# A change to a kernel

A Trainium2 kernel in raw Bass. Each change is traced through the code before it is run; then its result is given, and at the end why.

## The inputs

From the reference program:

~~~python
D_MODEL = 2048
BATCH = 1
SEQ = 256
DEPTH = 1
HEAD_DIM = 64
MOBA_HEADS = 16
MOBA_BLOCK = 256
MOBA_TOPK = 3
MOBA_Q_CHUNK = 128
SWA_Q_HEADS = 16
SWA_KV_HEADS = 4
SWA_WINDOW = 128
SWA_BLOCK = 128
N_GROUPS = 4
EXPERTS_PER_GROUP = 8
N_EXPERTS = N_GROUPS * EXPERTS_PER_GROUP
EXPERT_TOP_K = 2
D_EXPERT = D_MODEL // 4
MOE_BLOCK = 128
RMS_EPS = 1e-6
MOBA_W = MOBA_HEADS * HEAD_DIM
SWA_Q_W = SWA_Q_HEADS * HEAD_DIM
SWA_KV_W = SWA_KV_HEADS * HEAD_DIM
IN_SIZES = [MOBA_W, MOBA_W, MOBA_W, SWA_Q_W, SWA_KV_W, SWA_KV_W, D_MODEL, D_MODEL]
IN_COLS = sum(IN_SIZES)
kernel_name = "hybrid_moba_swa_sink_hiermoe_block"
_drawn_inputs = setup_inputs
def setup_inputs(seed: int = 0) -> dict:
    key = jax.random.key(seed)
    ks = jax.random.split(key, 20)
    L, D = DEPTH, D_MODEL
    f32 = jnp.float32
    nrm = lambda k, shape, fan_in: jax.random.normal(k, shape, f32) * fan_in ** -0.5
    gain = lambda k: 1.0 + 0.05 * jax.random.normal(k, (L, D), f32)
    return {
        "x": jax.random.normal(ks[0], (BATCH, SEQ, D), f32),
        "c": jax.random.normal(ks[1], (BATCH, D), f32),
        "w_ada": 0.5 * nrm(ks[2], (L, D, 6 * D), D),
        "b_ada": 0.02 * jax.random.normal(ks[3], (L, 6 * D), f32),
        "g_pre_mix": gain(ks[4]),
        "g_post_mix": gain(ks[5]),
        "w_in": nrm(ks[6], (L, D, IN_COLS), D),
        "swa_sinks": 0.5 * jax.random.normal(ks[7], (L, SWA_Q_HEADS), f32),
        "w_o_moba": nrm(ks[8], (L, MOBA_W, D), MOBA_W),
        "w_o_swa": nrm(ks[9], (L, SWA_Q_W, D), SWA_Q_W),
        "w_out": nrm(ks[10], (L, D, D), D),
        "g_pre_ffn": gain(ks[11]),
        "g_post_ffn": gain(ks[12]),
        "w_router_group": nrm(ks[13], (L, D, N_GROUPS), D),
        "b_router_group": 0.01 * jax.random.normal(ks[14], (L, N_GROUPS), f32),
        "w_router_expert": nrm(ks[15], (L, D, N_EXPERTS), D),
        "b_router_expert": 0.01 * jax.random.normal(ks[16], (L, N_EXPERTS), f32),
        "w_gate": nrm(ks[17], (L, N_EXPERTS, D, D_EXPERT), D),
        "w_up": nrm(ks[18], (L, N_EXPERTS, D, D_EXPERT), D),
        "w_down": nrm(ks[19], (L, N_EXPERTS, D_EXPERT, D), D_EXPERT),
    }
def setup_inputs(seed=0):
    import zlib
    import numpy as np
    out = dict(_drawn_inputs(seed))
    spreads = {}
    factors = {'g_post_ffn': 4.168}
    for name, (base, spread) in spreads.items():
        noise = np.random.default_rng([zlib.crc32(name.encode()), seed]).standard_normal(out[name].shape)
        drawn = base * np.exp(spread * noise) if base else spread * noise
        out[name] = __import__('jax').numpy.asarray(drawn.astype(out[name].dtype))
    for name, factor in factors.items():
        out[name] = (out[name] * factor).astype(out[name].dtype)
    return out
~~~

## The kernel

This version passes the check below. Parts that the changes do not touch are left out, as marked.

~~~python
import concourse.bass as bass
from concourse import mybir
F32 = mybir.dt.float32
F32R = mybir.dt.float32r
I32 = mybir.dt.int32
ALU = mybir.AluOpType
ACT = mybir.ActivationFunctionType
AX = mybir.AxisListType
P = 128
D = 2048
T = 256
TT = T // P
KB = D // P
NB = 512
DB = D // NB
# ... lines 16 to 20 left out
GROUPS, PER_GROUP = 4, 8
E = GROUPS * PER_GROUP
FE = 512
CAP = 64
# ... lines 25 to 33 left out
def decoder_block(nc, x, c, w_ada, b_ada, g_pre_mix, g_post_mix, w_in, swa_sinks, w_o_moba, w_o_swa, w_out,
                  g_pre_ffn, g_post_ffn, w_router_group, b_router_group, w_router_expert, b_router_expert,
                  w_gate, w_up, w_down, out):
    base = 16512
    def place(name, shape, dtype, at):
        return nc.alloc_sbuf_tensor_at(name, shape, dtype, offset=base + at)
    RING, V, XRES, SM = 0, 131072, 186368, 202752
    ring = place("ring", [P, 8, SLOT], F32, RING)
    xres = place("xres", [P, TT, D], F32, XRES)
    U0 = 65536
    hT_hi = place("hT_hi", [P, KB, T], F32R, U0)
    hT_lo = place("hT_lo", [P, KB, T], F32R, U0 + 16384)
    w_hi = place("w_hi", [P, SPLITS, NB], F32R, U0 + 32768)
    w_lo = place("w_lo", [P, SPLITS, NB], F32R, U0 + 40960)
    gates = place("gates", [P, TT, 2 * D], F32, U0 + 49152)
    gateA, gateB = gates[:, :, 0:D], gates[:, :, D:2 * D]
    xn = place("xn", [P, TT, KB, P], F32, U0 + 49152)
    qz = place("qz", [P, 2, 2, T], F32, XRES)
# ... lines 52 to 58 left out
    qk = place("qk", [P, 24, T], F32, V + 16384)
    vA = place("vA", [P, TT, HEADS * HD], F32, V + 40960)
    kB = place("kB", [P, KV, T], F32, V + 49152)
    vB = place("vB", [P, TT, KV * HD], F32, V + 53248)
    xnT = place("xnT", [P, KB, T], F32, V)
    yp = place("yp", [P, TT, KB, P], F32, V + 16384)
    y2 = place("y2", [P, TT, D], F32, V + 16384)
# ... lines 66 to 74 stand in the diff
    ye = place("ye", [P, D], F32, V + 40960)
    pick = place("pick", [P, TT, 2, CAP], F32, V + 49152)
    send = place("send", [P, T], F32, V + 50176)
    act = place("act", [P, 2, T], F32, V + 51200)
    actT = place("actT", [P, 2, 2, P], F32, V + 53248)
    mb = place("mb", [P, NB], F32, SM)
# ... lines 81 to 85 left out
    ident = place("ident", [P, P], F32, SM + 7680)
    msum_flat = place("msum", [P, 6 * KB], F32, SM + 8192)
    msum = msum_flat[:, :].rearrange("p (v k) -> p v k", k=KB)
    badac_flat = place("badac", [P, 6 * KB], F32, SM + 8576)
    badac = badac_flat[:, :].rearrange("p (v k) -> p v k", k=KB)
    gains_flat = place("gains", [P, 4 * KB], F32, SM + 8960)
    gains = gains_flat[:, :].rearrange("p (v k) -> p v k", k=KB)
# ... lines 93 to 98 stand in the diff
    nslope = place("nslope", [P, HEADS + 2], F32, SM + 9824)
    sink = place("sink", [P, HEADS], F32, SM + 9920)
    sel = place("sel", [P, 1], F32, SM + 10048)
    nsink = place("nsink", [P, HEADS], F32, SM + 9984)
    iota = place("iota", [P, T], F32, SM)
    wtok = place("wtok", [P, TT, 36], F32, SM + 1024)
    rank = place("rank", [P, TT, 34], F32, SM + 1312)
    wr = place("wr", [P, KB, 36], F32, SM + 1600)
    rbias = place("rbias", [P, 36], F32, SM + 3904)
    lg = place("lg", [P, TT, 36], F32, SM + 4064)
# ... lines 109 to 116 left out
    slot = place("slot", [P, 36], F32, SM + 5536)
    wsel = place("wsel", [P, 2], F32, SM + 5824)
    desc = place("desc", [P, E], F32, SM + 5696)
    upper = place("upper", [P, P], F32, SM + 6144)
    ones = place("ones", [P, P], F32, SM + 6656)
# ... lines 122 to 127 stand in the diff
    cmpj = place("cmpj", [P, 8, E], F32, V + 40960)
    eidf = place("eidf", [P, 8], F32, SM + 7552)
    bank = [nc.alloc_psum_tensor(f"bank{i}", [P, NB], F32) for i in range(8)]
    mod_rows = nc.dram_tensor("mod_rows", [4, D], F32, kind="Internal").ap()
    ada_v = w_ada[0].rearrange("(p h k) n -> p h k n", p=P, h=2)
# ... lines 133 to 142 left out
    def sem(name):
        return nc.alloc_semaphore(name)
    loaded = [sem(f"slot{s}_loaded") for s in range(8)]
    x_loaded, sink_loaded, rows_loaded, c_loaded, x_again = map(sem, (
        "x_loaded", "sink_loaded", "rows_loaded", "c_loaded", "x_again"))
    rows_T, cols_ready, vecs_T, vecs_rowed = map(sem, ("rows_T", "cols_ready", "vecs_T", "vecs_rowed"))
    c_sig, cond_ready, const_ready = map(sem, ("c_sig", "cond_ready", "const_ready"))
    ssq_done, inv_ready, rstd_ready = map(sem, ("ssq_done", "inv_ready", "rstd_ready"))
    xn_ready, xT_done, xT_evac = map(sem, ("xn_ready", "xT_done", "xT_evac"))
# ... lines 152 to 159 stand in the diff
        "pt_done", "pt_evac", "pv_done", "o_scaled", "ot_done", "ot_evac"))
# ... lines 161 to 168 stand in the diff
    acc_zero, picked, slots_done, slots_evac, got_done, got_evac = map(sem, (
        "acc_zero", "picked", "slots_done", "slots_evac", "got_done", "got_evac"))
    gu_half, sig_done, act_ready, aT_done, aT_evac = map(sem, (
        "gu_half", "sig_done", "act_ready", "aT_done", "aT_evac"))
    y_done, y_evac, send_ready, comb_done, comb_added = map(sem, (
        "y_done", "y_evac", "send_ready", "comb_done", "comb_added"))
    ov_go, ov_pick, ov_got, ov_in, ov_gu, ov_sig, ov_act, ov_aT, ov_aTe, ov_y, ov_ye, ov_comb = (
        sem(f"over_{n}") for n in ("go", "pick", "got", "in", "gu", "sig", "act", "aT", "aTe", "y", "ye", "comb"))
    acc_final, fin_ready, stored = sem("acc_final"), sem("fin_ready"), sem("stored")
# ... lines 178 to 180 left out
    C_GATES, C_O = 50, 82
    U_BLOCKS = 2 * KB
    U_GATES = U_BLOCKS + 7 * KB
    U_IN_END = U_GATES + 8 * KB
# ... lines 185 to 190 stand in the diff
        return ORDER[m % 8], m // 8 + 1
    def front(c):
        return c % 4, 16 * (c // 4 + 1)
    block = nc.Block()
    block.__enter__()
    @block.sync
    def _(sp):
# ... lines 198 to 202 left out
        def cols(v, hf, at):
            return v[:, hf, :, bass.ds(at, NB)]
        sp.dma_start(xres[:, :, :], x_v).then_inc(x_loaded, 16)
        for n in range(C_BLOCKS):
# ... lines 207 to 213 left out
            if part < 4:
                load(n % 4, cols(ada_v, part % 2, (part // 2) * D + q * NB))
            else:
                sp.dma_start(ring[:, n % 4, :].rearrange("p (k n) -> p k n", k=4),
                             in_q[:, q, :, COL_QA:COL_QA + 2 * NB]).then_inc(loaded[n % 4], 16)
        def in_block(n, col, sa, ada_to, split_to, last_split=True):
# ... lines 220 to 233 left out
        for b0, n, col in ((1, 1, COL_KA + NB), (2, 2, COL_QB), (4, 2, COL_VA)):
# ... lines 235 to 256 left out
        for n in range(16):
# ... lines 258 to 260 left out
            else:
                sp.wait_ge(split_ready, U_IN_END + 8 * (n - 3))
# ... lines 263 to 277 left out
        def expert_step(i, first):
            for m in range(24):
# ... lines 280 to 286 left out
                elif m < 6:
                    sp.wait_ge(split_used, U_END + CREDIT)
# ... lines 289 to 305 left out
        for t in range(TT):
            sp.wait_ge(fin_ready, t + 1)
            sp.dma_start(out_t[t], xres[:, t, :]).then_inc(stored, 16)
        sp.wait_ge(stored, 16 * TT)
    @block.gpsimd
    def _(pool):
# ... lines 312 to 332 left out
        pool.dma_start(sink[:, :], swa_sinks[0:1, :].broadcast_to([P, HEADS])).then_inc(sink_loaded, 16)
# ... lines 334 to 348 left out
        pool.dma_start(mod_rows.rearrange("v (k p) -> (v k) p", p=P), vrow[:, :]).then_inc(rows_stored, 16)
        pool.wait_ge(o_scaled, 17)
        pool.wait_ge(ot_evac, 17)
        pool.dma_start(xres[:, :, :], x_v).then_inc(x_again, 16)
        nc.gpsimd.iota(iota[:, :], pattern=[[1, T]], base=0, channel_multiplier=0,
# ... lines 354 to 358 left out
        nc.gpsimd.memset(ones[:, :], 1.0)
        nc.gpsimd.memset(upper[:, :], 1.0)
        pool.drain()
        for t in range(TT):
            nc.gpsimd.iota(wtok[:, t, 34:35], pattern=[[0, 1]], base=t * P, channel_multiplier=1,
                           allow_small_or_imprecise_dtypes=True)
# ... lines 365 to 373 stand in the diff
        for nb in range(DB):
            pool.wait_ge(gated, nb + 1)
            for t in range(TT):
                nc.gpsimd.tensor_tensor(
                    yp[:, t, nb * 4:(nb + 1) * 4, :],
                    gateA[:, t, nb * NB:(nb + 1) * NB].rearrange("p (k q) -> p k q", k=4),
                    gateB[:, t, nb * NB:(nb + 1) * NB].rearrange("p (k q) -> p k q", k=4), ALU.add)\
# ... lines 381 to 389 stand in the diff
    @block.scalar
    def _(sc_e):
        a = nc.scalar
        a_copy = lambda o, i_: a.activation(o, i_, ACT.Copy)
        def squares(n, src, buf):
            for t in range(TT):
                last = a.activation(buf, src[:, t, :], ACT.Square, accum_out=ssq[:, n, t:t + 1])
                sc_e.drain()
            last = sc_e.drain().then_inc(ssq_done, 1)
            sc_e.wait_ge(inv_ready, n + 1)
            a.activation(rstd[:, n, :], inv[:, n, :], ACT.Sqrt).then_inc(rstd_ready, 1)
# ... lines 401 to 408 left out
        squares(0, xres, gateA[:, 0, :])
        def ada_out(m):
            sc_e.wait_ge(ada_half, m * 2 + 2)
            sc_e.wait_ge(col_done, m + 1)
            a_copy(mb[:, :], bank[2][:, :]).then_inc(ada_evac, 1)
        def col_out(m, n):
            sc_e.wait_ge(col_done, m + 2)
            a_copy(msum_flat[:, bass.ds(n * 4, 4)], bank[2][:, 0:4]).then_inc(col_evac, 1)
        sc_e.sem_inc(col_evac, 1)
        for q in range(QUARTERS):
# ... lines 419 to 422 left out
            for k in range(4 * q, 4 * q + 4):
                if k % 4 == 0:
                    sc_e.wait_ge(xT_evac, 8)
                a.activation(xnT[:, k, :], xnT[:, k, :], ACT.Identity, bias=msum[:, 0, k:k + 1],
                             scale=colA[:, k:k + 1]).then_inc(xnT_mod, 1)
        def block_out(u_end, dst, banks=(0, 1), func=ACT.Copy):
            sc_e.wait_ge(split_used, u_end + CREDIT)
# ... lines 430 to 432 left out
        for n in range(2):
            block_out(U_BLOCKS, lambda t: qk[:, 4 * n + 2 * t:4 * n + 2 * t + 2, :].rearrange("p a t -> p (a t)"),
                      banks=((0, 1), (3, 4))[n])
# ... lines 436 to 447 left out
        sc_e.wait_ge(split_used, U_GATES + CREDIT)
# ... lines 449 to 452 left out
        a_copy(vB[:, :, :], bank[1][:, :].rearrange("p (t n) -> p t n", t=TT)).then_inc(block_evac, 1)
# ... lines 454 to 458 left out
        def exps(R, r, i):
# ... lines 460 to 462 left out
            for hh in range(2):
                for t, cut in ((0, t0), (1, t1)):
                    last = a.activation(sc[:, b, hh, cut], sc[:, b, hh, cut], ACT.Exp, scale=0.125,
                                        bias=nm[:, b, hh, t:t + 1], accum_out=den[:, b, hh, t:t + 1])
                if b == 1:
                    head = i * 4 + ((r // 2) * 2 + hh)
                    a.activation(esink[:, b, hh, :], nm[:, b, hh, :], ACT.Exp,
                                        bias=sink[:, bass.ds(head, 1)])
            sc_e.drain().then_inc(exped, 1)
        def pt_out(R, hh):
            sc_e.wait_ge(pt_done, R * 2 + (hh + 3))
            sc_e.wait_ge(pv_done, R * 2 + hh)
            a_copy(pT[:, hh, :], bank[5][:, 0:3 * P]).then_inc(pt_evac, 1)
        def ot_out(R, r, i):
            blk = i * 2 + (r // 2 + (0 if r % 2 == 0 else 16))
            sc_e.wait_ge(ot_done, R + 2)
            a_copy(qk[:, bass.ds(blk, 1), :].rearrange("p a t -> p (a t)"), bank[7][:, 0:T]).then_inc(ot_evac, 1)
        exps(0, 0, 0)
        with sc_e.Fori(0, 4) as i:
            for r in range(4):
# ... lines 483 to 491 left out
                if r % 2 == 1:
                    sc_e.wait_ge(split_used, i * 32 + (U_GATES + 16 * (r // 2 + 1) + CREDIT))
                    for t in range(TT):
                        last = a.activation(gates[:, t, bass.ds(i * 2 * NB + (r // 2) * NB, NB)], bank[t][:, :],
                                            ACT.Copy)
                    last.then_inc(block_evac, 1)
        sc_e.wait_ge(vecs_T, 1)
        a_copy(vrow[:, :], bank[2][0:4 * KB, 0:P]).then_inc(vecs_rowed, 1)
        sc_e.wait_ge(block_evac, 17)
        for nb in range(DB):
            for t in range(TT):
                cut = gates[:, t, :].rearrange("p (m n) -> p m n", m=2)[:, :, nb * NB:(nb + 1) * NB]
                last = a.activation(cut, cut, ACT.Sigmoid)
            last.then_inc(gate_ready, 1)
        for g in range(8):
            t, kq = g // 4, g % 4
            sc_e.wait_ge(yT_done, g + 1)
            a_copy(hT_hi[:, 4 * kq:4 * kq + 4, t * P:(t + 1) * P],
                   bank[g % 4][:, :].rearrange("p (k q) -> p k q", k=4)).then_inc(yT_hi, 1)
# ... lines 511 to 537 stand in the diff
                sc_e.wait_ge(aT_done, r + 1)
                a.activation(act[:, e, :], bank[e][:, 0:T], ACT.Sigmoid).then_inc(sig_done, 1)
            gather_out(r + 1)
            sc_e.wait_ge(aT_done, r + 2)
            a_copy(actT[:, :, :, :].rearrange("p e c s -> p (e c s)"), bank[2][:, :]).then_inc(aT_evac, 1)
            for nb in range(DB):
                sc_e.wait_ge(y_done, r * 4 + (nb + 1))
                sc_e.wait_ge(comb_done, r * 8 + (2 * nb + 2))
                a_copy(ye[:, nb * NB:(nb + 1) * NB], bank[3 + nb % 2][:, :]).then_inc(y_evac, 1)
        with sc_e.Fori(0, E // 4) as i:
            for x2 in range(2):
                pair(i * 2 + x2)
        sc_e.wait_ge(tables_ready, 2)
        n_over = sc_e.value_load(whole[0:1, 8:9], min_val=0, max_val=MAX_OVER)
        with sc_e.If(n_over > 0):
# ... lines 553 to 561 stand in the diff
                sc_e.wait_ge(ov_aT, j + 1)
                a_copy(actT[:, 0, :, :].rearrange("p c s -> p (c s)"), bank[2][:, 0:T]).then_inc(ov_aTe, 1)
                sc_e.wait_ge(ov_y, j + 1)
                for nb in range(DB):
                    last = a_copy(ye[0:CAP, nb * NB:(nb + 1) * NB], bank[3 + nb][0:CAP, :])
                last.then_inc(ov_ye, 1)
        sc_e.wait_ge(acc_final, 1)
        squares(3, acc, dump[:, :])
    @block.tensor
    def _(pe):
        mm, tr = nc.tensor.matmul, nc.tensor.transpose
        pe.sem_inc(split_used, CREDIT)
# ... lines 574 to 580 left out
        def ada(m, at):
            pe.wait_ge(col_evac, m + 1)
            for hf, (s, count) in enumerate(at):
                pe.wait_ge(loaded[s], count)
                for kk in range(8):
                    k = hf * 8 + kk
                    g = kk % 4
                    last = mm(bank[2][32 * g:32 * g + 32, :], condb[:, k, :], ring[:, s, kk * NB:(kk + 1) * NB],
                              start=(k < 4), stop=(k >= 12))
                last.then_inc(ada_half, 1)
        def col(m):
            pe.wait_ge(ada_evac, m + 1)
            for q in range(4):
                last = mm(bank[2][:, q:q + 1], mb[:, q * P:(q + 1) * P], sel[:, :], start=True, stop=True)
            last.then_inc(col_done, 1)
        def split_mm(o_of, hi, lo, k, b, start, stop):
            for t in range(TT):
                cut = slice(t * P, (t + 1) * P)
# ... lines 599 to 601 left out
            last.then_inc(split_used, 1)
        def split_mm_T(outs, k, b, start, stop):
            for blk in range(4):
                o = outs[blk // 2][:, (blk % 2) * T:(blk % 2 + 1) * T]
                cut = slice(blk * P, (blk + 1) * P)
# ... lines 607 to 610 left out
            last.then_inc(split_used, 1)
# ... lines 612 to 614 left out
        tr(bank[7][:, P:P + 4 * KB], grow[:, :], ident[0:4 * KB, 0:4 * KB]).then_inc(rows_T, 1)
        pe.wait_ge(cond_ready, 1)
        for q in range(QUARTERS):
            for part in range(2):
                ada(2 * q + part, [front(5 * q + 2 * part), front(5 * q + 2 * part + 1)])
                if q == 0 and part == 0:
                    for g in range(8):
                        t, kq = g // 4, g % 4
# ... lines 623 to 654 left out
        for k in range(KB):
# ... lines 656 to 659 left out
            for blk in range(2):
                o = bank[0][:, blk * T:(blk + 1) * T]
                cut = slice(blk * P, (blk + 1) * P)
# ... lines 663 to 665 left out
            for t in range(TT):
                o = bank[1][:, t * T:(t + 1) * T]
                cut = slice(t * P, (t + 1) * P)
# ... lines 669 to 671 left out
            last.then_inc(split_used, 1)
# ... lines 673 to 675 left out
        def scores(R, r, i):
# ... lines 677 to 679 left out
            for hh in range(2):
                o = bank[SB[hh]]
                q0, q1 = qz[:, b, hh, 0:P], qz[:, b, hh, P:T]
                if b == 0:
                    kk = i * 2 + (8 + r // 2)
# ... lines 685 to 724 left out
        with pe.Fori(0, 4) as i:
            for half in range(2):
# ... lines 727 to 731 left out
                for w in range(2):
# ... lines 733 to 742 left out
                    if w == 0:
                        col(m)
# ... lines 745 to 747 left out
        pe.wait_ge(vecs_ready, 1)
        pe.wait_ge(col_evac, ADA_BLOCKS + 1)
        tr(bank[2][0:4 * KB, 0:P], vecs[:, :, :].rearrange("p v k -> p (v k)"), ident[:, :]).then_inc(vecs_T, 1)
# ... lines 751 to 753 left out
        for nb in range(DB):
            if nb >= 2:
                pe.wait_ge(gated, nb - 1)
            for m in range(2):
                pe.wait_ge(oT_split, m + 1)
                outs = bank[4 * (nb % 2) + 2 * m:4 * (nb % 2) + 2 * m + 2]
                for kk in range(8):
                    pe.wait_ge(split_ready, U_IN_END + nb * 16 + m * 8 + kk + 1)
                    b = kk % SPLITS
                    split_mm(lambda t: outs[t][:, :], hT_hi, hT_lo, m * 8 + kk, b, kk == 0, kk == 7)
        pe.wait_ge(y_added, DB * TT)
        pe.wait_ge(gated, DB)
        for g in range(8):
            t, kq = g // 4, g % 4
            if g >= 4:
                pe.wait_ge(yT_ready, g - 3)
            for q in range(4):
                last = tr(bank[g % 4][:, q * P:(q + 1) * P], yp[:, t, 4 * kq + q, :], ident[:, :])
# ... lines 772 to 798 stand in the diff
        pe.wait_ge(rconst_ready, 1)
        mm(bank[5][:, 0:E], upper[:, :], em[:, 0, :], start=True, stop=True)
        mm(bank[5][:, E:2 * E], ones[:, :], em[:, 0, :], start=True, stop=False)
        mm(bank[5][:, E:2 * E], upper[:, :], em[:, 1, :], start=False, stop=True)
        mm(bank[5][:, 2 * E:3 * E], ones[:, :], em[:, 0, :], start=True, stop=False)
        mm(bank[5][:, 2 * E:3 * E], ones[:, :], em[:, 1, :], start=False, stop=True).then_inc(rank_done, 1)
        def gather(r1, first=False):
            pe.wait_ge(picked, r1 + 1)
            if not first:
                pe.wait_ge(got_evac, r1 * 4)
            for t in range(TT):
                last = mm(bank[7][:, 0:36], pick[:, t, :, :].rearrange("p e s -> p (e s)"), wtok[:, t, :],
# ... lines 811 to 823 stand in the diff
        gather(0, first=True)
        def uses(s, i3, more):
            return i3 * 48 + 16 * (FRONT_USES[s] + more)
        def gate_up(slots, o, got):
            for hf in range(2):
# ... lines 829 to 832 left out
                for kk in range(8):
                    k = hf * 8 + kk
                    for g in range(2):
                        last = mm(o[CAP * g:CAP * g + CAP, :].rearrange("p (m n) -> p m n", m=2), got(k),
                                  both[:, :, kk, g * T:(g + 1) * T], start=(k == 0), stop=(k == KB - 1))
                yield last
        def pair(r, i, x2):
            for e in range(2):
                pe.wait_ge(act_ready, r * 2 + (e + 1))
                if e == 0:
                    pe.wait_ge(got_evac, r * 4 + 4)
                sl = [(e_chunk(12 * x2 + 4 * e + q)[0],
                       uses(e_chunk(12 * x2 + 4 * e + q)[0], i, e_chunk(12 * x2 + 4 * e + q)[1])) for q in range(4)]
                for last in gate_up(sl, bank[e], lambda k: xeT[:, k, CAP * e:CAP * e + CAP]):
                    last.then_inc(gu_half, 1)
            gather(r + 1)
            for e in range(2):
# ... lines 850 to 852 left out
                for cb in range(2):
                    last = tr(bank[2][:, (2 * e + cb) * P:(2 * e + cb + 1) * P], act[:, e, cb * P:(cb + 1) * P],
# ... lines 855 to 889 left out
        with pe.If(n_over > 0):
            pe.wait_ge(got_evac, 4 * (E // 2 + 1))
            with pe.Fori(0, n_over) as j:
# ... lines 893 to 895 left out
                for k in range(KB):
                    for t in range(TT):
                        last = mm(bank[5 + k // 8][:, (k % 8) * CAP:(k % 8 + 1) * CAP], h[:, t, k, :],
# ... lines 899 to 903 left out
                for last in gate_up(sl, bank[0], lambda k: xeT[:, k, 0:CAP]):
# ... lines 905 to 907 left out
                for cb in range(2):
                    last = tr(bank[2][:, cb * P:(cb + 1) * P], act[:, 0, cb * P:(cb + 1) * P], ident[:, :])
# ... lines 910 to 913 left out
                for nb in range(DB):
                    for g in range(2):
                        for cb in range(2):
                            last = mm(bank[3 + nb][0:CAP, :], actT[:, 0, cb, CAP * g:CAP * g + CAP],
                                      ring[:, ORDER[4 + g], cb * D + nb * NB:cb * D + (nb + 1) * NB],
# ... lines 919 to 921 left out
                for nb in range(DB):
                    for t in range(TT):
                        last = mm(bank[2 * nb + t][:, :], send[0:CAP, t * P:(t + 1) * P],
                                  ye[0:CAP, nb * NB:(nb + 1) * NB], start=True, stop=True)
                last.then_inc(ov_comb, 1)
# ... lines 927 to 934 stand in the diff
            dve.wait_ge(rstd_ready, n + 1)
        dve.sem_inc(biased, 1)
        dve.sem_inc(o_scaled, 1)
        dve.sem_inc(act_ready, 2)
        dve.sem_inc(comb_added, 2)
        dve.wait_ge(const_ready, 1)
        v.tensor_reduce(sel[:, :], ident[:, 0:97:32], AX.X, ALU.add)
        dve.wait_ge(c_sig, 1)
        v.tensor_tensor(cc[:, 2, :], cc[:, 0, :], cc[:, 1, :], ALU.mult)
        dve.drain()
        v.tensor_copy(condb[:, :, :], cc[:, 2, :].unsqueeze(2).broadcast_to([P, KB, 32])).then_inc(cond_ready, 1)
# ... lines 946 to 952 stand in the diff
        for g in range(8):
            t, kq = g // 4, g % 4
            dve.wait_ge(xT_done, g + 1)
            v.tensor_copy(xnT[:, 4 * kq:4 * kq + 4, t * P:(t + 1) * P],
                          bank[5 + g % 2][:, :].rearrange("p (k q) -> p k q", k=4)).then_inc(xT_evac, 1)
        def split_steps(s, count, u, k0=0, k1=8):
            if k0 == 0:
                dve.wait_ge(loaded[s], count)
            hi_of = lambda k: w_hi[:, k % SPLITS, :]
            for k in range(k0, k1 + 1):
                if k < k1:
                    dve.wait_ge(split_used, u + (k + 1))
                    v.tensor_copy(hi_of(k), ring[:, s, k * NB:(k + 1) * NB]).then_inc(hi_done, 1)
                if k > k0:
                    dve.wait_ge(hi_done, u + k)
                    v.tensor_tensor(w_lo[:, (k - 1) % SPLITS, :], ring[:, s, (k - 1) * NB:k * NB],
                                    hi_of(k - 1).bitcast(F32), ALU.subtract).then_inc(split_ready, 1)
        for q in range(QUARTERS):
            cut = slice(4 * q, 4 * q + 4)
            dve.wait_ge(col_evac, 2 * q + 3)
            v.tensor_tensor(msum[:, 0:2, cut], msum[:, 0:2, cut], badac[:, 0:2, cut], ALU.add)
            dve.drain()
            v.scalar_tensor_tensor(colA[:, cut], msum[:, 1, cut], 1.0, gains[:, 0, cut], ALU.add, ALU.mult)\
                .then_inc(colA_ready, 1)
            dve.wait_ge(xnT_mod, 4 * (q + 1))
            v.tensor_copy(hT_hi[:, cut, :], xnT[:, cut, :])
            dve.drain()
            v.tensor_tensor(hT_lo[:, cut, :], xnT[:, cut, :], hT_hi[:, cut, :].bitcast(F32), ALU.subtract)\
                .then_inc(hT_ready, 1)
            split_steps(*front(5 * q + 4), 8 * q)
# ... lines 983 to 992 left out
        def bias_max(R, r, i):
# ... lines 994 to 1007 left out
            if b == 0:
                v.tensor_scalar(nm[:, b, :, :], mx[:, b, :, :], -0.125, None, ALU.mult).then_inc(nm_ready, 1)
# ... lines 1010 to 1042 left out
        for n, m, g in ((0, 2, 1), (3, 5, 3)):
            v.tensor_tensor(vecs[:, n, :], msum[:, m, :], gains[:, g, :], ALU.mult)
        v.tensor_copy(vecs[:, 1, :], msum[:, 3, :])
        v.scalar_tensor_tensor(vecs[:, 2, :], msum[:, 4, :], 1.0, gains[:, 2, :], ALU.add, ALU.mult)
        dve.drain().then_inc(vecs_ready, 1)
        dve.wait_ge(ot_evac, 17)
        dve.wait_ge(split_used, U_IN_END + CREDIT)
        for m in range(2):
            src = qk[:, 16 * m:16 * m + 8, :]
            cut = slice(8 * m, 8 * m + 8)
            v.tensor_copy(hT_hi[:, cut, :], src)
            dve.drain()
            v.tensor_tensor(hT_lo[:, cut, :], src, hT_hi[:, cut, :].bitcast(F32), ALU.subtract).then_inc(oT_split, 1)
        def gate_out(nb):
            dve.wait_ge(gate_ready, nb + 1)
            dve.wait_ge(split_used, U_IN_END + 16 * (nb + 1) + CREDIT)
            for m, gt in ((0, gateA), (1, gateB)):
                for t in range(TT):
                    cut = gt[:, t, nb * NB:(nb + 1) * NB]
                    last = v.tensor_tensor(cut, cut, bank[4 * (nb % 2) + 2 * m + t][:, :], ALU.mult)
            last.then_inc(gated, 1)
        for n in range(8):
            split_steps(*front(C_O + n), U_IN_END + 8 * n, 0, 4)
            if n % 2 == 0 and n > 0:
                gate_out(n // 2 - 1)
            split_steps(*front(C_O + n), U_IN_END + 8 * n, 4, 8)
        gate_out(DB - 1)
        for g in range(8):
            t, kq = g // 4, g % 4
            dve.wait_ge(yT_hi, g + 1)
# ... lines 1073 to 1096 stand in the diff
            v.tensor_tensor(tmp, vals, wide(top, n), ALU.is_equal)
            dve.drain()
            v.tensor_tensor(tmp, tmp, order.unsqueeze(1).broadcast_to([P, TT, n]), ALU.mult)
            dve.drain()
            v.tensor_reduce(m3[:, 3, :], tmp, AX.X, ALU.max)
            dve.drain()
            v.tensor_tensor(hot, tmp, wide(m3[:, 3, :], n), ALU.is_equal)
# ... lines 1104 to 1111 stand in the diff
        v.tensor_tensor(ex[:, :, 0:GROUPS], lg[:, :, 0:GROUPS], wide(m3[:, 0, :], GROUPS), ALU.subtract)
        first_of(goh[:, :, :], lg[:, :, 0:GROUPS], m3[:, 0, :], desc[:, 0:GROUPS], tg[:, :, :], GROUPS)
        v.tensor_scalar(tg[:, :, :], goh[:, :, :], -1.0, 1e30, ALU.add, ALU.mult)
        dve.drain()
        for t in range(TT):
            v.tensor_tensor(em[:, t, :].rearrange("p (g e) -> p g e", g=GROUPS),
                            lg[:, t, GROUPS:36].rearrange("p (g e) -> p g e", g=GROUPS),
                            tg[:, t, :].unsqueeze(2).broadcast_to([P, GROUPS, PER_GROUP]), ALU.add)
        dve.drain()
        v.tensor_reduce(m3[:, 1, :], em[:, :, :], AX.X, ALU.max)
        dve.drain()
        first_of(oh1[:, :, :], em[:, :, :], m3[:, 1, :], desc[:, :], te[:, :, :], E)
        v.scalar_tensor_tensor(em[:, :, :], oh1[:, :, :], -3e30, em[:, :, :], ALU.mult, ALU.add)
        dve.drain()
        v.tensor_reduce(m3[:, 2, :], em[:, :, :], AX.X, ALU.max)
# ... lines 1127 to 1130 left out
        v.tensor_tensor(em[:, :, :], oh1[:, :, :], oh2[:, :, :], ALU.add)
        dve.drain().then_inc(hot_ready, 1)
        dve.wait_ge(ex_done, 1)
        v.tensor_reduce(m3[:, 0, :], ex[:, :, 0:GROUPS], AX.X, ALU.add)
        dve.drain()
        v.scalar_tensor_tensor(m3[:, 0, :], ex[:, :, 4], 1.0, m3[:, 0, :], ALU.add, ALU.mult)
# ... lines 1137 to 1139 left out
        v.tensor_tensor(m3[:, 2, :], m3[:, 1, :], ex[:, :, 4], ALU.mult)
        v.tensor_tensor(oh1[:, :, :], oh1[:, :, :], wide(m3[:, 1, :], E), ALU.mult)
# ... lines 1142 to 1151 left out
        def pick_pair(r1, first=False):
            if not first:
                dve.wait_ge(got_done, r1 * 4)
# ... lines 1155 to 1160 left out
        pick_pair(0, first=True)
# ... lines 1162 to 1189 left out
        def pair(r):
# ... lines 1191 to 1199 left out
            for e in range(2):
# ... lines 1201 to 1203 left out
                v.tensor_tensor(act[:, e, :], act[:, e, :], bank[e][:, T:2 * T], ALU.mult).then_inc(act_ready, 1)
            for nb in range(DB):
                for t in range(TT):
                    dve.wait_ge(comb_done, r * 8 + (nb * 2 + t + 9))
                    cut = acc[:, t, nb * NB:(nb + 1) * NB]
                    v.tensor_tensor(cut, cut, bank[5 + t][:, :], ALU.add).then_inc(comb_added, 1)
# ... lines 1210 to 1216 left out
        with dve.If(n_over > 0):
            dve.wait_ge(got_done, 4 * (E // 2 + 1))
            with dve.Fori(0, n_over) as j:
                v.tensor_scalar(te[:, :, :], over[:, :, :], -0.5, None, ALU.is_gt)
                v.tensor_scalar(oh1[:, :, :], over[:, :, :], CAP - 0.5, None, ALU.is_lt)
                dve.drain()
                v.tensor_tensor(te[:, :, :], te[:, :, :], oh1[:, :, :], ALU.mult)
                dve.drain()
                v.scalar_tensor_tensor(oh1[:, :, :], over[:, :, :], 1.0, te[:, :, :], ALU.add, ALU.mult)
                v.tensor_tensor(oh2[:, :, :], wtok[:, :, 0:E], te[:, :, :], ALU.mult)
                dve.drain()
                v.tensor_reduce(rover[:, :], oh1[:, :, :], AX.X, ALU.add)
                v.tensor_reduce(tover[:, :, 0], oh2[:, :, :], AX.X, ALU.add)
                v.tensor_copy(tover[:, :, 1], wtok[:, :, 34])
                v.tensor_scalar(over[:, :, :], over[:, :, :], -float(CAP), None, ALU.add)
                dve.drain()
                v.tensor_scalar(rover[:, :], rover[:, :], -1.0, None, ALU.add)
                dve.drain()
                for t in range(TT):
                    last = v.tensor_scalar(pick[:, t, 0, :], iota[:, 0:CAP], rover[:, t:t + 1], None, ALU.is_equal)
                last.then_inc(ov_pick, 1)
                dve.wait_ge(ov_in, j + 1)
                v.tensor_scalar(send[0:CAP, :], iota[0:CAP, :], slot[0:CAP, 1:2], slot[0:CAP, 0:1],
                                ALU.is_equal, ALU.mult)
                dve.wait_ge(ov_sig, j + 1)
                v.tensor_tensor(act[:, 0, :], act[:, 0, :], bank[0][:, 0:T], ALU.mult)
                dve.drain()
                v.tensor_tensor(act[:, 0, :], act[:, 0, :], bank[0][:, T:2 * T], ALU.mult).then_inc(ov_act, 1)
                dve.wait_ge(ov_comb, j + 1)
                for nb in range(DB):
                    for t in range(TT):
                        cut = acc[:, t, nb * NB:(nb + 1) * NB]
# ... lines 1249 to 1255 stand in the diff
            dve.drain()
            v.tensor_tensor(xres[:, t, :], xres[:, t, :], acc[:, t, :], ALU.add).then_inc(fin_ready, 1)
    block.__exit__(None, None, None)
_INS = ["x", "c", "w_ada", "b_ada", "g_pre_mix", "g_post_mix", "w_in", "swa_sinks", "w_o_moba", "w_o_swa", "w_out",
        "g_pre_ffn", "g_post_ffn", "w_router_group", "b_router_group", "w_router_expert", "b_router_expert",
        "w_gate", "w_up", "w_down"]
def kernel(**inputs):
# ... lines 1263 to 1272 left out
    out = nc.dram_tensor("out_0", (1, T, D), F32, kind="ExternalOutput").ap()
# ... lines 1274 to 1276 left out
~~~

## The check

Each version is built for the chip and then run in the instruction-level simulator with its race detector on. The run must end, and the outputs must be finite and agree with the reference within bounds. A version can fail by a data race, a semaphore race, a deadlock, NaN or inf, wrong values, a read of memory that it has not written, or a refusal by the build. The simulator fills memory that was never written with NaN and refuses most reads of bytes that still belong to an earlier tile.

## Change 1, to the kernel above

~~~diff
--- before.py
+++ after.py
@@ -66,9 +66,8 @@
     h = place("h", [P, TT, KB, P], F32, V + 16384)
     acc = place("acc", [P, TT, D], F32, V)
     rowGm = place("rowGm", [P, D], F32, V)
-    rowAf = place("rowAf", [P, D], F32, V + 8192)
-    rowSf = place("rowSf", [P, D], F32, V + 32768)
-    h2T = place("h2T", [P, KB, T], F32, V + 32768)
+    dump_y = place("dump_y", [P, D], F32, V + 8192)
+    x2T = place("x2T", [P, KB, T], F32, V + 32768)
     dump = place("dump", [P, D], F32, V + 40960)
     xeT = place("xeT", [P, KB, P], F32, V + 32768)
     rowGf = place("rowGf", [P, D], F32, V + 32768)
@@ -93,6 +92,9 @@
     vecs = place("vecs", [P, 4, KB], F32, SM + 9216)
     colA = place("colA", [P, KB], F32, SM + 9472)
     cc = place("cc", [P, 3, KB], F32, SM + 9536)
+    gainF = place("gainF", [P, KB], F32, SM + 9472)
+    shiftF = place("shiftF", [P, KB], F32, SM + 9536)
+    ssq_part = place("ssq_part", [P, TT, DB], F32, SM + 5856)
     ssq = place("ssq", [P, 4, TT], F32, SM + 9728)
     inv = place("inv", [P, 4, TT], F32, SM + 9760)
     rstd = place("rstd", [P, 4, TT], F32, SM + 9792)
@@ -122,6 +124,8 @@
     over = place("over", [P, TT, E], F32, SM + 7168)
     tover = place("tover", [P, TT, 2], F32, SM + 7424)
     rover = place("rover", [P, TT], F32, SM + 7456)
+    swr = place("swr", [P, KB, 36], F32, V + 40960)
+    swp = place("swp", [P, 36], F32, SM + 4064)
     cnt = place("cnt", [P, E], F32, SM + 4064)
     cum = place("cum", [P, E], F32, SM + 4192)
     whole = place("whole", [P, 16], I32, SM + 7488)
@@ -152,8 +156,8 @@
     ada_half, ada_evac, col_done, col_evac = map(sem, ("ada_half", "ada_evac", "col_done", "col_evac"))
     colA_ready, xnT_mod, hT_ready = map(sem, ("colA_ready", "xnT_mod", "hT_ready"))
     hi_done, split_ready, split_used, block_evac = map(sem, ("hi_done", "split_ready", "split_used", "block_evac"))
-    vecs_ready, rows_stored, rowm_loaded, rowf_loaded = map(sem, (
-        "vecs_ready", "rows_stored", "rowm_loaded", "rowf_loaded"))
+    vecs_ready, rows_stored, rowm_loaded, colf_loaded, rowf_loaded = map(sem, (
+        "vecs_ready", "rows_stored", "rowm_loaded", "colf_loaded", "rowf_loaded"))
     qz_zero, qz_ready, scored, biased, nm_ready, exped = map(sem, (
         "qz_zero", "qz_ready", "scored", "biased", "nm_ready", "exped"))
     pt_done, pt_evac, pv_done, o_scaled, ot_done, ot_evac = map(sem, (
@@ -161,8 +165,10 @@
     gate_ready = sem("gate_ready")
     oT_split, gated, y_added, yT_done, yT_hi, yT_ready = map(sem, (
         "oT_split", "gated", "y_added", "yT_done", "yT_hi", "yT_ready"))
-    y2_evac, x2_ready, h_ready, h2T_done, h2T_evac = map(sem, (
-        "y2_evac", "x2_ready", "h_ready", "h2T_done", "h2T_evac"))
+    y2_squared, y2_evac, x2_ready, h_ready, x2T_done, x2T_evac = map(sem, (
+        "y2_squared", "y2_evac", "x2_ready", "h_ready", "x2T_done", "x2T_evac"))
+    x2T_evac1 = sem("x2T_evac1")
+    shift_in, shift_done = map(sem, ("shift_in", "shift_done"))
     router_loaded, rconst_ready, logits_done, ex_in, ex_done, hot_ready, rank_done, tables_ready = map(sem, (
         "router_loaded", "rconst_ready", "logits_done", "ex_in", "ex_done", "hot_ready", "rank_done",
         "tables_ready"))
@@ -185,6 +191,7 @@
     U_O_END = U_IN_END + 2 * DB * 8
     U_END = U_O_END + DB * KB
     CREDIT = SPLITS
+    FIRST_GATHER = (0, 1, 3, 4)
     def slot4(s):
         return ring[:, s, :].rearrange("p (k n) -> p k n", k=8)
     def e_chunk(m):
@@ -365,9 +372,9 @@
         nc.gpsimd.affine_select(out=upper[:, :], in_=upper[:, :], compare_op=ALU.is_gt, fill=0.0, base=0,
                                 pattern=[[1, P]], channel_multiplier=-1)
         pool.drain().then_inc(rconst_ready, 1)
-        pool.dma_start(wr[:, :, 0:GROUPS], w_router_group[0].rearrange("(p k) n -> p k n", k=KB))\
+        pool.dma_start(wr[:, :, 0:GROUPS], w_router_group[0].rearrange("(k p) n -> p k n", p=P))\
             .then_inc(router_loaded, 16)
-        pool.dma_start(wr[:, :, GROUPS:36], w_router_expert[0].rearrange("(p k) n -> p k n", k=KB))\
+        pool.dma_start(wr[:, :, GROUPS:36], w_router_expert[0].rearrange("(k p) n -> p k n", p=P))\
             .then_inc(router_loaded, 16)
         pool.dma_start(rbias[:, 0:GROUPS], b_router_group[0:1, :].broadcast_to([P, GROUPS])).then_inc(router_loaded, 16)
         pool.dma_start(rbias[:, GROUPS:36], b_router_expert[0:1, :].broadcast_to([P, E])).then_inc(router_loaded, 16)
@@ -381,9 +388,11 @@
                     .then_inc(y_added, 1)
         pool.wait_ge(y_added, DB * TT)
         pool.wait_ge(rows_stored, 16)
-        for n, row in ((0, rowGm), (2, rowAf), (1, rowSf)):
-            pool.dma_start(row[:, :], mod_rows[n:n + 1, :].broadcast_to([P, D])).then_inc(rowm_loaded, 16)
-        pool.wait_ge(h_ready, TT)
+        pool.dma_start(rowGm[:, :], mod_rows[0:1, :].broadcast_to([P, D])).then_inc(rowm_loaded, 16)
+        for n, col in ((2, gainF), (1, shiftF)):
+            pool.dma_start(col[:, :], mod_rows[n].rearrange("(p k) -> p k", k=KB)).then_inc(colf_loaded, 16)
+        pool.wait_ge(y2_evac, DB)
+        pool.wait_ge(ssq_done, 2)
         nc.gpsimd.memset(acc[:, :, :], 0.0).then_inc(acc_zero, 1)
         pool.wait_ge(acc_final, 1)
         pool.dma_start(rowGf[:, :], mod_rows[3:4, :].broadcast_to([P, D])).then_inc(rowf_loaded, 16)
@@ -511,27 +520,41 @@
         for nb in range(DB):
             sc_e.wait_ge(split_used, U_O_END + 16 * (nb + 1) + CREDIT)
             for t in range(TT):
-                last = a_copy(y2[:, t, nb * NB:(nb + 1) * NB], bank[4 + 2 * (nb % 2) + t][:, :])
-            last.then_inc(y2_evac, 1)
-        sc_e.wait_ge(y2_evac, DB)
-        squares(1, y2, dump[:, :])
-        sc_e.wait_ge(x2_ready, 1)
-        squares(2, xres, dump[:, :])
-        for g in range(8):
-            t, kq = g // 4, g % 4
-            sc_e.wait_ge(h2T_done, g + 1)
-            a_copy(h2T[:, 4 * kq:4 * kq + 4, t * P:(t + 1) * P],
-                   bank[g % 4][:, :].rearrange("p (k q) -> p k q", k=4)).then_inc(h2T_evac, 1)
+                a.activation(dump_y[:, 0:NB], bank[4 + 2 * (nb % 2) + t][:, :], ACT.Square,
+                             accum_out=ssq_part[:, t, nb:nb + 1])
+                sc_e.drain()
+            sc_e.drain().then_inc(y2_squared, 1)
+        sc_e.wait_ge(inv_ready, 2)
+        a.activation(rstd[:, 1, :], inv[:, 1, :], ACT.Sqrt).then_inc(rstd_ready, 1)
+        for g in range(DB):
+            sc_e.wait_ge(x2T_done, g + 1)
+            a_copy(x2T[:, 4 * g:4 * g + 4, 0:P], bank[g][:, :].rearrange("p (k q) -> p k q", k=4))\
+                .then_inc(x2T_evac, 1)
+        for t in range(TT):
+            sc_e.wait_ge(x2_ready, DB * (t + 1))
+            a.activation(dump_y[:, :], xres[:, t, :], ACT.Square, accum_out=ssq[:, 2, t:t + 1])
+            sc_e.drain()
+        sc_e.drain().then_inc(ssq_done, 1)
+        sc_e.wait_ge(inv_ready, 3)
+        a.activation(rstd[:, 2, :], inv[:, 2, :], ACT.Sqrt).then_inc(rstd_ready, 1)
+        sc_e.drain()
+        for t in range(TT):
+            a.activation(h[:, t, :, :], xres[:, t, :].rearrange("p (q k) -> p k q", k=KB), ACT.Copy,
+                         scale=rstd[:, 2, t:t + 1]).then_inc(h_ready, 1)
         sc_e.wait_ge(ex_in, 1)
         a.activation(ex[:, :, :], ex[:, :, :], ACT.Exp).then_inc(ex_done, 1)
-        def gather_out(r1):
+        def gather_out(r1, banks=(7, 7, 7, 7)):
             sc_e.wait_ge(slots_done, r1 + 1)
             a_copy(slot[:, :], bank[7][:, 0:36]).then_inc(slots_evac, 1)
             for g in range(4):
                 sc_e.wait_ge(got_done, r1 * 4 + (g + 1))
-                a_copy(xeT[:, 4 * g:4 * g + 4, :], bank[7][:, :].rearrange("p (k s) -> p k s", k=4))\
-                    .then_inc(got_evac, 1)
-        gather_out(0)
+                for kk in range(4):
+                    k = 4 * g + kk
+                    last = a.activation(xeT[:, k, :], bank[banks[g]][:, kk * P:(kk + 1) * P], ACT.Identity,
+                                        bias=shiftF[:, k:k + 1], scale=gainF[:, k:k + 1])
+                last.then_inc(got_evac, 1)
+        sc_e.wait_ge(colf_loaded, 32)
+        gather_out(0, FIRST_GATHER)
         def pair(r):
             for e in range(2):
                 sc_e.wait_ge(gu_half, r * 4 + 2 * (e + 1))
@@ -553,9 +576,9 @@
             with sc_e.Fori(0, n_over) as j:
                 sc_e.wait_ge(ov_got, j + 1)
                 a_copy(slot[0:CAP, 0:2], bank[7][0:CAP, 0:2])
-                for n in range(2):
-                    last = a_copy(xeT[:, 8 * n:8 * n + 8, 0:CAP],
-                                  bank[5 + n][:, :].rearrange("p (k s) -> p k s", k=8))
+                for k in range(KB):
+                    last = a.activation(xeT[:, k, 0:CAP], bank[5 + k // 8][:, (k % 8) * CAP:(k % 8 + 1) * CAP],
+                                        ACT.Identity, bias=shiftF[:, k:k + 1], scale=gainF[:, k:k + 1])
                 last.then_inc(ov_in, 1)
                 sc_e.wait_ge(ov_gu, j + 1)
                 a.activation(act[:, 0, :], bank[0][:, 0:T], ACT.Sigmoid).then_inc(ov_sig, 1)
@@ -772,27 +795,32 @@
             last.then_inc(yT_done, 1)
         pe.wait_ge(yT_ready, 8)
         for nb in range(DB):
+            if nb == 2:
+                pe.wait_ge(shift_in, 1)
+                pe.wait_ge(rconst_ready, 1)
+                mm(bank[0][:, 0:36], ones[:, :], swp[:, :], start=True, stop=True).then_inc(shift_done, 1)
             if nb >= 2:
                 pe.wait_ge(y2_evac, nb - 1)
+                pe.wait_ge(y2_squared, nb - 1)
             for k in range(KB):
                 pe.wait_ge(split_ready, U_O_END + nb * 16 + k + 1)
                 split_mm(lambda t: bank[4 + 2 * (nb % 2) + t][:, :], hT_hi, hT_lo, k, k % SPLITS, k == 0,
                          k == KB - 1)
+        pe.wait_ge(shift_in, 2)
         for g in range(8):
             t, kq = g // 4, g % 4
-            if g == 0:
-                pe.wait_ge(h_ready, TT)
-            if g >= 4:
-                pe.wait_ge(h2T_evac, g - 3)
+            pe.wait_ge(x2_ready, g + 1)
             for q in range(4):
-                last = tr(bank[g % 4][:, q * P:(q + 1) * P], h[:, t, 4 * kq + q, :], ident[:, :])
-            last.then_inc(h2T_done, 1)
-        pe.wait_ge(h2T_evac, 8)
-        pe.wait_ge(router_loaded, 64)
-        pe.wait_ge(y2_evac, DB)
+                k = 4 * kq + q
+                last = tr(bank[g][:, q * P:(q + 1) * P], xres[:, t, k * P:(k + 1) * P], ident[:, :])
+            last.then_inc(x2T_done, 1)
         for t in range(TT):
             for k in range(KB):
-                last = mm(bank[4][:, t * 64:t * 64 + 36], h2T[:, k, t * P:(t + 1) * P], wr[:, k, :],
+                if t == 0 and k % 4 == 0:
+                    pe.wait_ge(x2T_evac, k // 4 + 1)
+                if t == 1 and k % 4 == 0:
+                    pe.wait_ge(x2T_evac1, k // 4 + 1)
+                last = mm(bank[t][:, 0:36], x2T[:, k, t * P:(t + 1) * P], wr[:, k, :],
                           start=(k == 0), stop=(k == KB - 1))
         last.then_inc(logits_done, 1)
         pe.wait_ge(hot_ready, 1)
@@ -811,13 +839,16 @@
                           start=(t == 0), stop=(t == TT - 1))
             last.then_inc(slots_done, 1)
             for g in range(4):
-                if g == 0:
+                if first:
+                    pe.wait_ge(h_ready, TT)
+                elif g == 0:
                     pe.wait_ge(slots_evac, r1 + 1)
                 else:
                     pe.wait_ge(got_evac, r1 * 4 + g)
+                o = bank[FIRST_GATHER[g] if first else 7]
                 for kk in range(4):
                     for t in range(TT):
-                        last = mm(bank[7][:, kk * P:(kk + 1) * P], h[:, t, 4 * g + kk, :],
+                        last = mm(o[:, kk * P:(kk + 1) * P], h[:, t, 4 * g + kk, :],
                                   pick[:, t, :, :].rearrange("p e s -> p (e s)"), start=(t == 0), stop=(t == TT - 1))
                 last.then_inc(got_done, 1)
         pe.wait_ge(tables_ready, 1)
@@ -927,8 +958,8 @@
     @block.vector
     def _(dve):
         v = nc.vector
-        def inverse(n):
-            dve.wait_ge(ssq_done, n + 1)
+        def inverse(n, squared):
+            dve.wait_ge(ssq_done, squared)
             v.tensor_scalar(inv[:, n, :], ssq[:, n, :], 1.0 / D, EPS, ALU.mult, ALU.add)
             dve.drain()
             v.reciprocal(inv[:, n, :], inv[:, n, :]).then_inc(inv_ready, 1)
@@ -946,7 +977,7 @@
         dve.wait_ge(rows_T, 1)
         v.tensor_copy(badac_flat[:, :], bank[7][:, 0:6 * KB])
         v.tensor_copy(gains_flat[:, :], bank[7][:, P:P + 4 * KB])
-        inverse(0)
+        inverse(0, 1)
         for t in range(TT):
             v.tensor_scalar(xn[:, t, :, :], xres[:, t, :].rearrange("p (k q) -> p k q", k=KB),
                             rstd[:, 0, t:t + 1], None, ALU.mult).then_inc(xn_ready, 1)
@@ -1073,24 +1104,48 @@
             cut = (slice(None), slice(4 * kq, 4 * kq + 4), slice(t * P, (t + 1) * P))
             v.tensor_tensor(hT_lo[cut], bank[g % 4][:, :].rearrange("p (k q) -> p k q", k=4),
                             hT_hi[cut].bitcast(F32), ALU.subtract).then_inc(yT_ready, 1)
+        def router_weights():
+            dve.wait_ge(router_loaded, 64)
+            col = lambda n: vecs[:, n, :].unsqueeze(2).broadcast_to([P, KB, 36])
+            v.tensor_tensor(swr[:, :, :], wr[:, :, :], col(1), ALU.mult)
+            dve.drain()
+            v.tensor_reduce(swp[:, :], swr[:, :, :].rearrange("p k n -> p n k"), AX.X, ALU.add).then_inc(shift_in, 1)
+            v.tensor_tensor(wr[:, :, :], wr[:, :, :], col(2), ALU.mult)
+        def y_out(nb):
+            dve.wait_ge(split_used, U_O_END + 16 * (nb + 1) + CREDIT)
+            for t in range(TT):
+                cut = slice(nb * NB, (nb + 1) * NB)
+                last = v.tensor_tensor(y2[:, t, cut], bank[4 + 2 * (nb % 2) + t][:, :], rowGm[:, cut], ALU.mult)
+            last.then_inc(y2_evac, 1)
         for n in range(8, 16):
-            split_steps(*front(C_O + n), U_IN_END + 8 * n)
-        dve.wait_ge(rowm_loaded, 48)
+            split_steps(*front(C_O + n), U_IN_END + 8 * n, 0, 4)
+            if n == 8:
+                dve.wait_ge(rconst_ready, 1)
+                router_weights()
+            elif n == 10:
+                dve.wait_ge(rowm_loaded, 16)
+            if n % 2 == 0 and n > 8:
+                y_out(n // 2 - 5)
+            if n == 14:
+                dve.wait_ge(shift_done, 1)
+                v.tensor_tensor(rbias[:, :], rbias[:, :], bank[0][:, 0:36], ALU.add).then_inc(shift_in, 1)
+            split_steps(*front(C_O + n), U_IN_END + 8 * n, 4, 8)
+        y_out(DB - 1)
         dve.wait_ge(x_again, 16)
-        inverse(1)
+        dve.wait_ge(y2_squared, DB)
+        v.tensor_reduce(ssq[:, 1, :], ssq_part[:, :, :], AX.X, ALU.add)
+        dve.drain()
+        inverse(1, 1)
         for t in range(TT):
-            v.scalar_tensor_tensor(y2[:, t, :], y2[:, t, :], rstd[:, 1, t:t + 1], rowGm[:, :], ALU.mult, ALU.mult)
-        dve.drain()
-        v.tensor_tensor(xres[:, :, :], xres[:, :, :], y2[:, :, :], ALU.add)
-        dve.drain().then_inc(x2_ready, 1)
-        by_block = lambda ap: ap.rearrange("p (q k) -> p k q", k=KB)
-        inverse(2)
-        for t in range(TT):
-            v.scalar_tensor_tensor(h[:, t, :, :], by_block(xres[:, t, :]), rstd[:, 2, t:t + 1],
-                                   by_block(rowAf[:, :]), ALU.mult, ALU.mult)
-        dve.drain()
-        for t in range(TT):
-            v.tensor_tensor(h[:, t, :, :], h[:, t, :, :], by_block(rowSf[:, :]), ALU.add).then_inc(h_ready, 1)
+            for nb in range(DB):
+                cut = slice(nb * NB, (nb + 1) * NB)
+                v.scalar_tensor_tensor(xres[:, t, cut], y2[:, t, cut], rstd[:, 1, t:t + 1], xres[:, t, cut],
+                                       ALU.mult, ALU.add).then_inc(x2_ready, 1)
+        for g in range(DB):
+            dve.wait_ge(x2T_done, DB + g + 1)
+            v.tensor_copy(x2T[:, 4 * g:4 * g + 4, P:T], bank[DB + g][:, :].rearrange("p (k q) -> p k q", k=4))\
+                .then_inc(x2T_evac1, 1)
+        inverse(2, 2)
         def wide(ap, n):
             return ap.unsqueeze(2).broadcast_to([P, TT, n])
         def first_of(hot, vals, top, order, tmp, n):
@@ -1104,8 +1159,9 @@
             dve.drain()
         dve.wait_ge(rconst_ready, 1)
         dve.wait_ge(logits_done, 1)
-        v.tensor_tensor(lg[:, :, :], bank[4][:, 0:P].rearrange("p (t n) -> p t n", t=TT)[:, :, 0:36],
-                        rbias[:, :].unsqueeze(1).broadcast_to([P, TT, 36]), ALU.add)
+        for t in range(TT):
+            v.scalar_tensor_tensor(lg[:, t, :], bank[t][:, 0:36], rstd[:, 2, t:t + 1], rbias[:, :], ALU.mult,
+                                   ALU.add)
         dve.drain()
         v.tensor_reduce(m3[:, 0, :], lg[:, :, 0:GROUPS], AX.X, ALU.max)
         dve.drain()
@@ -1249,7 +1305,7 @@
                         last = v.tensor_tensor(cut, cut, bank[2 * nb + t][:, :], ALU.add)
                 last.then_inc(ov_go, 1)
         dve.drain().then_inc(acc_final, 1)
-        inverse(3)
+        inverse(3, 3)
         dve.wait_ge(rowf_loaded, 16)
         for t in range(TT):
             v.scalar_tensor_tensor(acc[:, t, :], acc[:, t, :], rstd[:, 3, t:t + 1], rowGf[:, :], ALU.mult, ALU.mult)
~~~

### Trace

1. Hunks in order.
 - Buffers: rowAf, rowSf and h2T go; dump_y (V+8192), x2T (V+32768), gainF (SM+9472), shiftF (SM+9536), ssq_part (SM+5856), swr (V+40960) and swp (SM+4064) come in.
 - Semaphores: colf_loaded, y2_squared, x2T_done, x2T_evac, x2T_evac1, shift_in, shift_done; FIRST_GATHER.
 - Pool: wr layout `(k p)`; one row load, two column loads; acc memset waits.
 - Scalar: squares from PSUM, x2T copies, h, affine in gather_out and in the overflow branch.
 - Tensor: shift matmul in bank 0, x2 transposes in banks 0-7, logits in banks 0/1, first gather in 0,1,3,4.
 - Vector: inverse(n, squared), router_weights, y_out, x2 update, x2T second half, logits formula.

2. Small overlays. colA is 64 bytes and ends at 9536; cc is 192 bytes and ends at 9728. gainF and shiftF fit inside them. Both old tensors served the front, and `rows_stored` follows `vecs_T`, far later. ssq_part spans 5856-5888, above wsel's end at 5832 and below upper at 6144. Lines 109-116, which could hold a neighbour, are left out. swp lies over lg, and lg is first written after logits_done, hence after PE read swp.

3. Feature order of the router. `col(m)` puts column q*128+p of a block on partition p, so vecs[p,v,k] is feature k*128+p. The new wr has the same order, and x2T takes `xres[:, t, k*P:(k+1)*P]`, also k*128+p. The three agree.

4. Feature order of the experts. h uses `(q k) -> p k q`, so the gathered partition q, index k is feature 16q+k. gainF and shiftF use `(p k) -> p k`, feature 16p+k. Row 2 is gain times (1+scale) and row 1 the shift, as vecs holds them. An empty slot now carries the shift instead of zero; it is finite, and send multiplies it by the slot's weight of zero.

5. Algebra. Logits become rstd·(x2·(g∘W)) + shift·W + b. swp sums over k, the ones matmul over partitions, and rbias gains it once. For the post-mix norm the squares are taken of raw PSUM y; y2 = y·Gm, then y2·rstd + xres. This matches the removed lines.

6. Router weights. At n=8 DVE waits rconst_ready and router_loaded 64, both posted by Pool before its gated loop. swr is written, drained and reduced to swp with shift_in 1. Then wr is scaled in place, behind the read of the old wr. PE reads wr only after x2_ready, which follows DVE drains. The lost PE wait on router_loaded is covered this way. swr overlaps x2T's upper half, whose writers start after x2T_done, later than the reduce.

7. Deadlock in the interleaved splits. `split_steps(...,0,4)` does hi 0-3 and lo 0-3; (4,8) does the rest. n=10: y_out(0) needs units through n=9, all supplied. PE nb=2 needs y2_evac 1, y2_squared 1 and shift_in 1, all from n=10 or earlier. n=12: y_out(1) needs n=11's units, supplied. n=14: DVE waits shift_done, which PE posts at the start of nb=2 from inputs already supplied. PE nb=3 needs y2_evac 2, given at n=12. y_out(3) follows the loop. No cycle appears.

8. Is y2 written over live yp? Both start at V+16384. DVE waited yT_hi 8 before n=8, and that follows all transposes of yp. rowGm is waited for at n=10, before the first y_out.

9. Banks 4-7 while y is evacuated. Scalar and Vector both wait on the same split_used value and then both read `bank[4 + 2 * (nb % 2) + t]`. For nb=0, ACT squares bank 4 while DVE may multiply bank 4. Is that a conflict? No semaphore orders the two. The Trainium skill's PSUM page says two engines on one bank and quadrant collide on silicon, reads against reads included. Neither read changes bytes, so no value hazard arises in an ordinary read/write race model. Whether the simulator's detector treats two reads as a bank conflict is not shown. This stays open as the principal risk. PE's reuse at nb=2 and 3 does wait for both y2_evac and y2_squared.

10. x2 and the transposes. DVE posts x2_ready in order t, nb, so count g+1 is exactly block g. Banks 1-3 are free by yT_ready 8, bank 0 by shift_in 2; banks 4-7 by DVE's own y_out and its y2_squared DB wait before x2. Scalar empties banks 0-3 and DVE 4-7, so these do not share a bank. Logits t=0 write bank 0 after x2T_evac 1; t=1 writes bank 1 after x2T_evac 4 was already waited for. Second-half reads wait x2T_evac1.

11. Norm semaphores. ssq_done runs 1 (front), 2 (x2), 3 (final); inverse takes 1, 1, 2, 3. inv_ready and rstd_ready both run 1..4. ACT waits inv_ready 2, then 3, and squares(3) waits 4. ssq_part is read after y2_squared 4, which is posted by a drain. All counts meet.

12. h over y2. ACT writes h after x2_ready 8 and inv_ready 3; DVE's last y2 read precedes x2_ready 8. ACT drains between rstd and its use as scale. Scale as a `[P,1]` pointer is supported by ACTIVATE; the new form pairs it with Copy and a default bias. The ScalarE page lists pointer scale generally.

13. acc memset covers rowGm and dump_y. Pool waits y2_evac 4, the last rowGm read, and ssq_done 2, posted after the last dump_y write. h lies at V+16384 and is outside, so the dropped h_ready wait was not protecting it.

14. First gather. Banks 0 and 1 were last read for logits, before picked; bank 3 by x2T_evac; bank 4 by x2T_evac1 1. Slots in bank 7 need x2T_evac1 4, waited at logits k=12. With separate banks no slots_evac wait is needed. The first gate_up in bank 0 waits got_evac 4. The next gather writes bank 7 after got_evac 4, which follows ACT's slot copy. xeT overlays x2T, whose PE reads ended at logits_done.

15. Overflow branch. Sixteen activations read 64 columns each from banks 5 and 6, k//8 and k%8 consistent with PE's writes; last one posts ov_in on an in-order engine. colf_loaded 32 was already waited on by ACT.

16. Forecast: counts, layouts and overlays close. The riskiest new access is the paired ACT and DVE read of banks 4-7. PE's paired waits on y2_evac and y2_squared close the write side; only a detector that objects to two reads would fail it. A pass is likelier, with B as the alternative.

Verdict before the run: it passes the check (chance of passing: 71 in 100).

### Result

The version failed with a data race.

~~~text
PsumBankConflict: PSUM bank conflict (core 0): DVE READ(bank4) and the earlier Activation READ(bank4) both use PSUM bank 4, partitions 0-31, and nothing orders them: the earlier instruction is Activation instruction #261 and engine DVE is only synchronized with Activation instructions through #260.
Prior Instruction I-1250 : ACT Activation wait:S[split_used]>=356 out=[dt.float32@dump_y_75_set:[[2048, 128], [1, 512]], dt.float32@ssq_part_100_set:[[8, 128], [1, 1]]] in=[dt.float32@bank4_set:[[512, 128], [1, 512]], 0, 1, 0] func=ActivationFunctionType.Square 
Current Instruction I-6379 : DVE TensorTensor wait:S[split_used]>=356 out=[dt.float32@y2_71_set:[[4096, 128], [1, 512]]] in=[dt.float32@bank4_set:[[512, 128], [1, 512]], dt.float32@rowGm_74_set:[[2048, 128], [1, 512]]] op=AluOpType.mult 
~~~

## Trying a fix

Step 9 found this: the message's Activation #261, the Square, and DVE's TensorTensor in `y_out` both read bank 4 after `split_used` 356, and DVE is synchronized only through #260. `y_out` needs a wait for `y2_squared`, `nb + 1`, which orders every round.

~~~diff
--- before.py
+++ after.py
@@ -1113,4 +1113,5 @@
             v.tensor_tensor(wr[:, :, :], wr[:, :, :], col(2), ALU.mult)
         def y_out(nb):
+            dve.wait_ge(y2_squared, nb + 1)
             dve.wait_ge(split_used, U_O_END + 16 * (nb + 1) + CREDIT)
             for t in range(TT):
~~~

The drain that posts `y2_squared` follows both squares of a round, so DVE reads a bank pair only after Scalar has left it, in all four rounds. Scalar's squares wait only for `split_used`, whose units DVE has supplied before each `y_out`, so no cycle arises. PE still waits for both readers. The unseen risk lies later: the x2 transposes, the reordered router arithmetic or the first gather may hide a second fault. Chance of passing: 77 in 100.

The patched version passed the check.

The pass confirms that the added wait orders the two readers, and the check found no second fault; the patched version was not run on a chip. It cures the fault. With one post a round, DVE's read of the t = 0 bank also waits for the t = 1 square, an overlap given up. The waits on `split_used` in `y_out`, on `y2_squared` in PE and on its count `DB` in DVE become implied.

## Why change 1 failed

The Trainium skill's PSUM page decides it: two engines on one bank and quadrant need an order even when both only read. Before the change only ACT read the y results there, through `a_copy(y2[...])`, and DVE read them from SBUF. A chip would be harmed where the reads overlap: the page measured ScalarE and VectorE reads raising `PSUM_COLLISION` and returning wrong data. This kernel was not run on a chip.

The trace in hindsight. Step 9 found the exact pair and then mis-weighed it. It wrote "Neither read changes bytes, so no value hazard arises in an ordinary read/write race model", right after citing the page that counts reads against reads. That page also says colliding readers mostly get wrong data, so the value hazard was stated there. How the detector treats two reads was not stated before the run, but the page alone was enough to count the pair as a fault.

Step 16 carried the error into the forecast by calling a pass likelier. PE's paired waits do "close the write side", but they order PE after both readers and say nothing about ACT against DVE. Identical wait values on two engines, with no wait on `y2_squared` in `y_out`, were enough to forecast the conflict. The counts in steps 7 and 11 hold, and the patched version passed with them unchanged.

To carry over. When a change lets two engines access the same quadrant of one PSUM bank, look for a wait, or a chain of waits, that orders one access after the other, even when both are reads. A shared wait on the producer releases both engines and does not order them against each other.
